# Transformer block with differential attention, dilated attention and gated feed-forward

A Trainium2 kernel in Tile, and a series of changes to it. Each change is traced through the code, then its result is given.

The kernel normalises the input, projects it, runs two attention branches, mixes them through gates and finishes with a convolved, gated feed-forward stage. Matmul operands are split into a high and a low float32r part by ScalarE and VectorE, and `mm3` adds three products into a PSUM bank. The value projection walks the 56 entries of `steps_v`, a block scheme of seven products per column half: `fetch_v` loads raw weights ahead, `ready_v` splits them, `step_v` multiplies, and `take_v` and `put_v` move the quarters to `v_d`. Between those steps the loop squares the rows for `rstd`, builds the rotary tables and reloads columns of `xT`. Tile derives the waits between conflicting accesses from the order of reads and writes in the code, and `behind_marks` adds queue-order edges behind chosen instructions.

## The inputs

The reference program's inputs, by name, type and shape:

~~~text
x: float32 [1, 1024, 1024]
positions: int32 [1, 1024]
pre_mix_g: float32 [1, 1024]
w_in: float32 [1, 1024, 8192]
diff_lambda: float32 [1, 4, 64]
diff_head_g: float32 [1, 128]
w_a_out: float32 [1, 512, 1024]
w_b_out: float32 [1, 512, 1024]
w_mix_out: float32 [1, 1024, 1024]
post_mix_g: float32 [1, 1024]
pre_ffn_g: float32 [1, 1024]
w_up: float32 [1, 1024, 5632]
conv_w: float32 [1, 3, 5632]
conv_b: float32 [1, 5632]
w_down: float32 [1, 2816, 1024]
post_ffn_g: float32 [1, 1024]
~~~

## The kernel

This version passes the check below. Parts that the changes do not touch are left out, as marked.

~~~python
import functools
import itertools
import math
from contextlib import ExitStack, contextmanager, nullcontext
import numpy as np
import concourse.bacc as bacc
import concourse.bass as bass
import concourse.tile as tile
from concourse import mybir
from concourse._compat import with_exitstack
from concourse.bass_utils import run_bass_kernel_spmd
from concourse.masks import make_identity
F32 = mybir.dt.float32
F32R = mybir.dt.float32r
I32 = mybir.dt.int32
AF = mybir.ActivationFunctionType
ALU = mybir.AluOpType
AX = mybir.AxisListType
PSUM = bass.MemoryType.PSUM
DRAM = bass.MemoryType.DRAM
P = 128
S = 1024
D = 1024
KC = D // P
AH, QK = 4, 64
BG, BH = 3, 4
DIL = (1, 4, 8)
FF = 2816
NF = FF // P
EPS = 1e-6
THETA = 10000.0
LAM_INIT = 0.8 - 0.6 * math.exp(0.0)
MAGIC = 12582912.0
# ... lines 34 to 36 left out
NEG = -1.0e30
FULL = 3
NH = NF // 2
AHEAD, T1_AT, LAST = 4, 5, 7
MIX_UNITS = {3: (0,), 4: (1,), 5: (2, 4), 6: (3, 5), 7: (6, 7)}
START_GATES, A_FILLS, B_GATES = 1, ("gpgg", "gpvgg", "wgpgg", "xgPVgg"), 3
SLOTS = 18
LEFT_PAD = 48
XT_BUFS, NORM_AT, ANGLES_AT, SINES_AT, TABLES_AT, STORE_AT = 6, 11, 21, 29, 34, {22: 0, 24: 3, 28: 2, 32: 1}
K_FIRST = (4, 0, 5, 1, 6, 2, 7, 3)
RSQRT_MAGIC = float(0x5F3759DF)
QA, KA, VA, QB, KB, VB, GT = 0, 512, 1024, 1536, 3072, 4608, 6144
# ... lines 49 to 57 left out
class Joined:
    def __init__(self, tiles):
        self.tiles = tiles
    def __getitem__(self, at):
        rows, cols = at
        n = cols.start // 512
        return self.tiles[n][rows, cols.start - n * 512 : cols.stop - n * 512]
@with_exitstack
def trunk(ctx: ExitStack, tc: tile.TileContext, a, out):
    nc = tc.nc
    dma = nc.sync.dma_start
    def open_pool(stack, name, bufs=1, side="left", **kw):
        if "space" not in kw:
            kw.update(side=side, reuse_waits="tile")
        return stack.enter_context(tc.tile_pool(name=name, bufs=bufs, **kw))
    edge = open_pool(ctx, "edge", side="right").tile([P, 24], F32, name="edge")
# ... lines 74 to 80 left out
    def psum(dt=F32, pool=acc, tag="acc"):
        return pool.tile([P, 512], dt, tag=tag, name=tag)
    raws_in = []
    def slot_w(pool=None, bufs=6):
        return [(pool or wpool).tile([P, 512], F32R, tag=t, name=n, bufs=bufs) for t, n in (("wh", "whi"), ("wl", "wlo"))]
    def load_raw(src, tag="raw", width=512, parts=1):
        raw = (raws_in[-1].tile([P, 512], F32, tag=tag, name="raw") if isinstance(tag, str) else tag)[:, :width]
        if src is None:
            return raw
        if parts > 1:
            for c in range(0, width, width // parts):
                dma(raw[:, c : c + width // parts], src[:, c : c + width // parts])
            return raw
        to = raw if src.dtype == F32 else raw.bitcast(I32)
        dma(to if len(src.shape) == 2 else to.rearrange("p (b c) -> p b c", c=src.shape[-1]), src)
        return raw
    def load_unit(src, pool=None, tag="w", bufs=3, scale=None):
        if pool:
            hi, lo = (pool.tile([P, 1024], F32R, tag=t, name=n, bufs=bufs) for t, n in zip(tag, ("whi", "wlo")))
        else:
            hi, lo = (Joined(t) for t in zip(*(slot_w() for _ in range(2))))
        for sl in halves():
            raw = load_raw(src[:, sl])
            if scale is None:
                split(hi[:, sl], lo[:, sl], raw)
            else:
                nc.scalar.activation(hi[:, sl], raw, AF.Copy, scale=scale)
                nc.vector.scalar_tensor_tensor(lo[:, sl], raw, scale, hi[:, sl].bitcast(F32), op0=ALU.mult, op1=ALU.subtract)
        return hi, lo
    def sub(eng, lo, src, hi):
        eng.tensor_tensor(lo, src, hi.bitcast(F32), op=ALU.subtract)
    def split(hi, lo, src, eng=None):
        nc.scalar.activation(hi, src, AF.Copy)
        sub(eng or nc.vector, lo, src, hi)
    def mm3(o, sh, sl, mh, ml, first, last, on=False):
        nc.tensor.matmul(o, sh, mh, start=first, stop=False, skip_group_check=on)
        nc.tensor.matmul(o, sl, mh, start=False, stop=False, skip_group_check=on)
        nc.tensor.matmul(o, sh, ml, start=False, stop=last, skip_group_check=on)
    def rsqrt(ss, n, pool, tag, eps=EPS):
        width = ss.shape[-1]
        v, y, w = (pool.tile([P, width], F32, tag=tag + c, name=tag + c) for c in "vyw")
        if isinstance(eps, float):
            nc.vector.tensor_scalar(v, ss, 1.0 / n, eps, op0=ALU.mult, op1=ALU.add)
        else:
            nc.vector.scalar_tensor_tensor(v, ss, 1.0 / n, eps, op0=ALU.mult, op1=ALU.add)
        nc.vector.tensor_scalar(y.bitcast(I32), v.bitcast(I32), -0.5, RSQRT_MAGIC, op0=ALU.mult, op1=ALU.add)
        f = 1.0
        for _ in range(3):
            if width == 1:
                nc.vector.tensor_scalar(w, y, y, v, op0=ALU.mult, op1=ALU.mult)
                nc.vector.tensor_scalar(y, w, -3.0 * f * f, y, op0=ALU.add, op1=ALU.mult)
            else:
                nc.vector.tensor_tensor(w, y, y, op=ALU.mult)
                nc.vector.tensor_tensor(w, w, v, op=ALU.mult)
                nc.vector.scalar_tensor_tensor(y, w, -3.0 * f * f, y, op0=ALU.add, op1=ALU.mult)
            f = -2.0 * f * f * f
        nc.vector.tensor_scalar(y, y, 1.0 / f, None, op0=ALU.mult)
        return y
    def rsqrt_row(x, y):
        v, r, w = (tiny.tile([P, 1], F32, tag="r1" + c, name="r1" + c) for c in "vyw")
# ... lines 141 to 149 left out
    def unscaled(g):
        nc.vector.tensor_scalar(g, g, -0.5 / D, None, op0=ALU.mult)
    def halves():
        return [slice(i * 512, (i + 1) * 512) for i in range(2)]
    ident = const.tile([P, P], F32, name="ident")
    make_identity(nc, ident)
    ones = const.tile([P, LEFT_PAD], F32, name="ones")
# ... lines 157 to 159 left out
    ghead = const.tile([P, 1], F32, name="ghead")
    tab_d = dram.tile([3, P, S], F32, name="tab_d")
    oa_d = dram.tile([AH, P, S], F32, name="oa_d")
    ob_d = dram.tile([BH, P, S], F32, name="ob_d")
    og_d = dram.tile([BH, BG, P, S], F32, name="og_d")
    st_d = dram.tile([BH, BG, 2, S], F32, name="st_d")
    e_d = dram.tile([BH, BG, S], F32, name="e_d")
    v_d = dram.tile([S, 2048], F32, name="v_d")
    gt_d = dram.tile([2 * KC, P, S], F32, name="gt_d")
    x2_d = dram.tile([S, D], F32, name="x2_d")
    c_d = dram.tile([NF, P, S], F32, name="c_d")
# ... lines 171 to 174 left out
    xh = xg.tile([P, KC, S], F32R, name="xh")
    xl = xg.tile([P, KC, S], F32R, name="xl")
# ... lines 177 to 187 left out
    def put_gate(i, sl, ps):
        t = rt.tile([P, 512], F32, tag="t2", name="gate")
        nc.vector.tensor_tensor(t, ps, rstd_row[:, sl], op=ALU.mult)
        nc.scalar.dma_start(gt_d[i][:, sl], t)
    def gate(i):
        return proj_t(GT + i * P, lambda half, sl, ps: put_gate(i, sl, ps))
    due, clock, marks = [], [0], {}
    @contextmanager
    def behind_marks():
        with ExitStack() as stack:
            for ins in marks.values():
                stack.enter_context(tc.issue_after(ins))
            yield
    def later(n, fn, ahead=30):
        due.append((clock[0] + n, fn, ahead))
        due.sort(key=lambda d: d[0])
    def do_due():
        _, fn, ahead = due.pop(0)
        with tc.high_priority(offset=ahead) if ahead else nullcontext():
            fn()
# ... lines 208 to 217 left out
    def rest_due(weight):
        n = len(due)
        while due:
            do_due()
            yield weight / n
# ... lines 223 to 240 left out
    rstd_row = open_pool(attn, "row", side="right").tile([P, S], F32, name="rstd_row")
# ... lines 242 to 244 left out
    t2, t3, t4 = ([xw0.tile([P, 4, 512], F32R, tag=n + p, name=n + p) for p in "hl"] for n in ("t2", "t3", "t4"))
# ... lines 246 to 248 left out
    def f32(v):
        return v.bitcast(F32)
    def tt(o, x, y, op=ALU.subtract):
        nc.vector.tensor_tensor(o, x, y, op=op)
    def slot(name, shape=(P, S), dt=F32R):
        return slots.tile(list(shape), dt, tag="slot", name=name, bufs=SLOTS)
    def new_tabs():
        return [tabs.tile([P, S], F32, tag=t, name=t) for t in ("cos", "sin")]
    def angles(pos, sin_of, cos_of, tmp):
        ang = tmp.tile([P, S], F32, tag="ang", name="ang")
        kk = tmp.tile([P, S], F32, tag="kk", name="kk")
        for sl, p in zip(halves(), pos):
            nc.vector.tensor_copy(ang[:, sl], p.bitcast(I32))
        nc.vector.tensor_scalar(ang, ang, cols[:, 0:1], None, op0=ALU.mult)
        for dst, off in ((sin_of, 0.0), (cos_of, 0.25)):
            nc.vector.tensor_scalar(kk, ang, 1.0 / (2 * math.pi), off, op0=ALU.mult, op1=ALU.add)
            nc.vector.tensor_scalar(kk, kk, MAGIC, -MAGIC, op0=ALU.add, op1=ALU.add)
            nc.vector.scalar_tensor_tensor(dst, kk, -C1, ang, op0=ALU.mult, op1=ALU.add)
            nc.vector.scalar_tensor_tensor(dst, kk, -C2, dst, op0=ALU.mult, op1=ALU.add)
            nc.vector.scalar_tensor_tensor(dst, kk, -C3, dst, op0=ALU.mult, op1=ALU.add)
            shift = off * 2 * math.pi
            nc.vector.tensor_scalar(dst, dst, 3.1415925 - shift, -3.1415925 - shift, op0=ALU.min, op1=ALU.max)
    def load_tabs(first, n):
        cos, sin = new_tabs()
        for q in range(P // n):
            to = slice(q * n, (q + 1) * n)
            dma(cos[to], tab_d[0][first : first + n])
            dma(sin[to], tab_d[1 if q % 2 else 2][first : first + n])
        return cos, sin
    nlam = const.tile([P, 1], F32, name="nlam")
    t1_raw = [tb.tile([P, 2, 512], F32, tag=t, name="t1") for t in ("kk", "ang")]
    def plus(out, x, g, y, op):
        nc.vector.scalar_tensor_tensor(out, x, g, y, op0=ALU.mult, op1=op)
    def split_x(k, sl, src):
        g = gpre[:, k : k + 1]
        nc.scalar.activation(xh[:, k, sl], src, AF.Copy, scale=g)
        plus(xl[:, k, sl], src, g, f32(xh[:, k, sl]), ALU.subtract)
    def sums_x(k, low, high):
        g1, g2 = gpre[:, k : k + 1], gpre[:, k + 4 : k + 5]
        e, o = (tb.tile([P, 2, 512], F32, tag=t, name=t) for t in ("sin", "cos"))
        nt1 = t1_raw[k // 2][:, k % 2]
        nc.scalar.activation(e[:, 0], low[:, 512:], AF.Copy, scale=g1)
        plus(nt1, low[:, :512], g1, e[:, 0], ALU.subtract)
        nc.scalar.activation(b12[0][:, k], nt1, AF.Copy, scale=-1.0)
        plus(b12[1][:, k], nt1, -1.0, f32(b12[0][:, k]), ALU.subtract)
        plus(o[:, 0], high[:, 512:], g2, nt1, ALU.add)
        split(t2[0][:, k], t2[1][:, k], o[:, 0])
        plus(e[:, 1], high[:, 512:], g2, e[:, 0], ALU.subtract)
        split(t3[0][:, k], t3[1][:, k], e[:, 1])
        plus(o[:, 1], high[:, :512], g2, o[:, 0], ALU.subtract)
        split(t4[0][:, k], t4[1][:, k], o[:, 1])
        split_x(k + 4, halves()[1], high[:, 512:])
    ssx = tb.tile([P, 8], F32, name="ssx")
    def norm_x(m):
        t = tb.tile([P, S], F32, tag=("sin", "cos")[m % 2], name="rows")
        dma(t, a["x"][m * P : (m + 1) * P])
        nc.scalar.activation(t, t, AF.Square, accum_out=ssx[:, m : m + 1])
        if m == 7:
            nc.vector.tensor_copy(rstd, rsqrt(ssx, D, tb, "rx"))
    def make_sines(*tab):
        nc.scalar.activation(tab[0], tab[0], AF.Sin)
        nc.scalar.activation(tab[1], tab[1], AF.Sin, bias=half_pi)
    def make_tables(*tab):
        spread = rstd_row.rearrange("p (m q) -> p m q", q=P)
        nc.vector.tensor_copy(spread, rstd.unsqueeze(2).to_broadcast([P, 8, P]))
        neg = tb.tile([P, S], F32, tag="kk", name="neg")
        for half, sl in enumerate(halves()):
            row = psum(F32, ps_s, "s")
            for b in range(4):
                nc.tensor.transpose(row[:, b * P : (b + 1) * P], spread[:, half * 4 + b], ident)
            nc.scalar.activation(rstd_row[:, sl], row, AF.Copy)
        for sl in halves():
            plus(neg[:, sl], tab[0][:, sl], -1.0, rstd_row[:, sl], ALU.mult)
            tt(tab[0][:, sl], tab[0][:, sl], rstd_row[:, sl], ALU.mult)
            tt(tab[1][:, sl], tab[1][:, sl], rstd_row[:, sl], ALU.mult)
        for t, to in zip((tab[1], tab[0], neg), tab_d):
            nc.gpsimd.dma_start(to, t)
    def lambda_scale():
        lv = load_raw(a["diff_lambda"].partition_broadcast(P), next(tags), 4 * QK)
        lp = load_raw(None, next(tags), 2 * QK).rearrange("p (a d) -> p a d", a=2)
        lv4 = lv.rearrange("p (a b d) -> p a b d", a=2, b=2)
        tt(lp, lv4[:, :, 0, :], lv4[:, :, 1, :], ALU.mult)
        ls, le = (tiny.tile([P, 2], F32, tag="mx", name="ls") for _ in range(2))
        nc.vector.tensor_reduce(ls, lp, axis=AX.X, op=ALU.add)
        nc.scalar.activation(le, ls, AF.Exp)
        tt(nlam, le[:, 1:2], le[:, 0:1])
        nc.vector.tensor_scalar(nlam, nlam, -LAM_INIT, None, op0=ALU.add)
    with ExitStack() as st_y:
        wv = open_pool(st_y, "wv")
        yv = open_pool(st_y, "yv")
        xs_of = {"p1": b11, "p2": b21, "p5": b12, "p6": t2, "p7": t3, "p4": t4, "p3": b22}
        steps_v = [(p, 0, k) for k in range(4) for p in ("p2", "p1")] + [("p2", 1, k) for k in range(4)]
        steps_v += [(p, i, k) for i in range(2) for p in ("p1", "p5", "p6", "p7", "p4", "p3") if i or p != "p1" for k in range(4)]
        wz = [t[:, k % 2] for t in [wv.tile([P, 2, 512], F32, tag=f"wz{i}", name="wz") for i in range(2)] for k in range(2)]
        ready, got_v = {}, {}
        tags = rt_tags = itertools.cycle(("raw", "t1", "t2"))
        def more_tags():
            for tag in itertools.cycle(("ang", "kk", "sin", "cos")):
                t = tb.tile([P, S], F32, tag=tag, name="raw")
                for sl in halves():
                    yield t[:, sl]
                    yield next(rt_tags)
        def new_y(name, pool=None):
            return [(pool or yv).tile([P, 512], F32, tag=f"y{name}{m}", name="yv") for m in range(4)]
        def fetch_v(n):
            p, i, k = steps_v[n]
            which = {"p1": ((0, 0),), "p2": ((0, 1),), "p5": ((1, 0), (1, 1)), "p6": ((0, 0),), "p7": ((0, 0), (1, 0)),
                     "p4": ((1, 1),), "p3": ((0, 1),)}[p]
            got_v[n] = [load_raw(a["w_v"][j * 4 + k][:, (2 * i + c) * 512 : (2 * i + c + 1) * 512], next(tags), parts=1 if n else 2)
                        for c, j in which]
        def ready_v(n, w=512):
            p, _, k = steps_v[n]
            raw = got_v.pop(n)
            src = wz[k] if p in ("p5", "p6", "p3") else raw[0]
            if p == "p5":
                tt(src, *raw, ALU.add)
            if p == "p6":
                tt(src, src, raw[0])
            if p == "p7":
                tt(src, *raw)
            if p == "p3":
                tt(src, raw[0], src)
            ready[n] = slot_w()
            for c in range(0, 512, w):
                split(*(t[:, c : c + w] for t in ready[n]), src[:, c : c + w])
        def take_v(p, i, m, ps):
            r0, r1 = (rstd[:, j * 4 + m : j * 4 + m + 1] for j in range(2))
            def copy(to, r):
                if i or p in ("p7", "p4"):
                    nc.scalar.activation(to, ps, AF.Copy, scale=r)
                else:
                    nc.scalar.activation(to, ps, AF.Copy)
            def add(to, r):
                if i:
                    plus(to, ps, r, to, ALU.add)
                else:
                    tt(to, ps, to, ALU.add)
            if p == "p2":
                nc.scalar.activation(quarter[0, i][m], ps, AF.Copy)
            if p == "p1":
                tt(quarter[0, i][m], ps, quarter[0, i][m], ALU.add)
            if p == "p6":
                copy(quarter[1, i][m], r1)
            if p == "p7":
                copy(quarter[3, i][m], r1)
            if p == "p4":
                copy(quarter[2, i][m], r0)
            if p == "p3":
                add(quarter[1, i][m], r1)
        def put_v(q, i, scale):
            c, j = q // 2, q % 2
            for m in range(4):
                y, tk = quarter[q, i][m], j * 4 + m
                if scale:
                    nc.vector.tensor_scalar(y, y, rstd[:, tk : tk + 1], None, op0=ALU.mult)
                nc.gpsimd.dma_start(v_d[tk * P : (tk + 1) * P, (2 * i + c) * 512 : (2 * i + c + 1) * 512], y)
        quarter = {(0, i): new_y(f"a{i}") for i in range(2)}
        banks, fifth = {}, {}
        def step_v(n):
            p, i, k = steps_v[n]
            x = xs_of[p]
            if p in ("p1", "p2", "p5") and k == 0:
                left = p == "p1"
                banks[left] = ([psum() for _ in range(3)] + [psum(F32, ps_o, "o")] if left else
                               [psum(F32, q, t) for q, t in ((ps_s, "s"), (pt, "pt")) for _ in range(2)])
            use = banks[p in ("p1", "p6", "p7", "p4")]
            wh, wl = ready.pop(n)
            for m in range(4):
                tk = slice(m * P, (m + 1) * P)
                mm3(use[m], x[0][:, k, tk], x[1][:, k, tk], wh, wl, k == 0 and p in ("p1", "p2", "p5"), k == 3, p in ("p6", "p7", "p4", "p3"))
            if k < 3:
                return
            with tc.high_priority(offset=80):
                for m in range(4):
                    take_v(p, i, m, use[m])
            if p == "p7":
                for m in range(4):
                    r, y = rstd[:, 4 + m : 5 + m], quarter[3, i][m]
                    plus(y, banks[False][m], r, y, ALU.add)
        with ExitStack() as st0:
            prep = open_pool(st0, "prep")
            xts = {}
            def load_x(j, half, parts=(512,)):
                if half == 0:
                    xts[j] = prep.tile([P, S], F32, tag="xt", name="xt", bufs=XT_BUFS)
                c = half * 512
                for w in parts:
                    dma(xts[j][:, c : c + w], a["xT"][K_FIRST[j]][:, c : c + w])
                    c += w
            zeros = f32(t4[1])[:, 0]
            nc.vector.memset(zeros[:, :256], 0.0)
            idle = psum(F32, pt, "pt")
            for _ in range(4):
                nc.tensor.matmul(idle[:, :256], zeros[:, :P], zeros[:, :256], start=True, stop=True)
            nc.scalar.activation(rstd[:, 0:1], ones[:, 0:1], AF.Copy)
            for j in range(KC):
                fetch_v(j)
# ... lines 446 to 452 left out
                for w in parts:
                    split_x(K_FIRST[j], slice(c, c + w), xts[j][:, c : c + w])
                    c += w
                if j:
                    ready_v(j)
                if j in (4, 6):
                    sums_x(j // 2 - 2, xts[j - 3], xts[j - 4])
            load_x(6, 1)
            load_x(7, 1)
            sums_x(2, xts[5], xts[4])
            dma(cols, a["cols"])
            dma(ghead, a["diff_head_g"])
# ... lines 465 to 469 left out
            for n in range(8, 10):
                ready_v(n)
            sums_x(3, xts[7], xts[6])
            for n in range(10, 12):
                ready_v(n)
        yw = open_pool(st_y, "yw")
        made, fetched, again = 12, 14, []
        quarter.update({(q, 0): new_y(f"b{q}", yw) for q in range(1, 4)})
        for n in range(8, len(steps_v)):
            p, i, k = steps_v[n]
            while fetched < min(n + (8 if n <= TABLES_AT else 10), len(steps_v)):
                fetch_v(fetched)
                fetched += 1
            while made < min(n + 5, len(steps_v)):
                ready_v(made)
                made += 1
            if 0 <= n - NORM_AT < 8:
                norm_x(n - NORM_AT)
            if n == NORM_AT + 8:
                lambda_scale()
            if n == TABLES_AT + 1:
                tags = more_tags()
            if n == ANGLES_AT:
                pos = [load_raw(a["positions"][sl].partition_broadcast(P), next(tags)) for sl in halves()]
                args = [tb.tile([P, S], F32, tag=n_, name=n_) for n_ in ("sin", "cos")]
                angles(pos, *args, tb)
            if n in STORE_AT:
                put_v(STORE_AT[n], 0, STORE_AT[n] < 2)
            if n == SINES_AT:
                make_sines(*args)
            if n == TABLES_AT:
                make_tables(*args)
            if (p, i, k) == ("p6", 1, 0):
                quarter[1, 1] = new_y("a0")
                quarter[3, 1] = new_y("b3", yw)
                quarter[2, 1] = new_y("b2", yw)
            step_v(n)
            if k == 3 and i and p in ("p1", "p7", "p4"):
                put_v({"p1": 0, "p7": 3, "p4": 2}[p], 1, p == "p1")
            if (p, i) == ("p5", 1):
                again.append(load_raw(a["xT"][k][:, 512:], next(tags)))
            if (p, i) == ("p7", 1):
                split_x(k, halves()[1], again[k])
        put_v(1, 1, False)
    st_v.close()
    tabs = open_pool(attn, "tabs", side="right")
# ... lines 516 to 528 left out
    def split_values(vs, res):
        with behind_marks():
            for v in vs:
                res.append(v_tiles())
                split(*res[-1], v)
    def rotated(ps, cos, sin, sl, quarter):
        t1 = rt.tile([P, 512], F32, tag="t1", name="t1")
        t2 = rt.tile([P, 512], F32, tag="t2", name="t2")
        for q in range(P // quarter):
            src, dst = slice((q ^ 1) * quarter, ((q ^ 1) + 1) * quarter), slice(q * quarter, (q + 1) * quarter)
            nc.scalar.activation(t1[dst], ps[src], AF.Copy)
        nc.vector.tensor_tensor(t2, ps, cos[:, sl], op=ALU.mult)
        nc.vector.tensor_tensor(t1, t1, sin[:, sl], op=ALU.mult)
        nc.vector.tensor_tensor(t2, t2, t1, op=ALU.add)
        return t2
    def v_tiles():
        return [slot(t, (P, 4, 256)) for t in ("vh", "vl")]
    def turned(blocks, pool, bufs):
        ps = psum(F32, pt, "pt")
        for n, t in enumerate(blocks):
            nc.tensor.transpose(ps[:, n * P : (n + 1) * P], t, ident)
        w = len(blocks) * P
        o = pool.tile([P, 2, 512], F32R, tag="pt", name="pt", bufs=bufs)
        split(o[:, 0, :w], o[:, 1, :w], ps[:, :w])
        return o[:, :, :w].rearrange("p t (n q) -> p t n q", q=P)
# ... lines 554 to 563 left out
    mask_a = wk_a.tile([P, 512], F32, name="mask_a")
# ... lines 565 to 571 left out
        def put_q(half, sl, ps):
            t = rotated(ps, cos_a, sin_a, sl, 32)
            nc.scalar.activation(q0[u, sl], t[u], AF.Copy)
            nc.scalar.activation(q1[v, sl], t[v], AF.Copy)
            nc.vector.tensor_tensor(q0[v, sl], t[u], q0[u, sl].bitcast(F32), op=ALU.subtract)
            nc.vector.tensor_tensor(q1[u, sl], t[v], q1[v, sl].bitcast(F32), op=ALU.subtract)
# ... lines 578 to 587 left out
    def attend_a(h, i, ops, vs, out_sb, pair):
        q0, q1, k0, k1, l0, l1 = ops
        scale = QK ** -0.5
        if i // 4 not in out_sb:
            out_sb[i // 4] = (wk_a.tile([P, 512], F32, tag="osb", name="osb", bufs=2),
                              tiny.tile([P, 4], F32, tag="eps4", name="eps4", bufs=2))
# ... lines 594 to 597 left out
        mx = tiny.tile([P, 2, 2], F32, tag="mx", name="mx")
        sc = []
        for c, (qq, kk, ll) in enumerate(((q0, k0, l0), (q1, k1, l1))):
            s_sb = wk_a.tile([P, S], F32, tag="s", name="s", bufs=4)
# ... lines 602 to 612 left out
        negm = tiny.tile([P, 2], F32, tag="negm", name="negm")
        nc.vector.tensor_scalar(negm, mx[:, :, 0], -scale, None, op0=ALU.mult)
        den = tiny.tile([P, 2], F32, tag="den", name="den")
# ... lines 616 to 619 left out
        rc = tiny.tile([P, 1], F32, tag="rc", name="rc")
        nc.vector.reciprocal(rc, den[:, 1:2])
        ratio = tiny.tile([P, 1], F32, tag="ratio", name="ratio")
# ... lines 623 to 631 left out
        def turn(g):
            t = turned([two[n][:, b * P : (b + 1) * P] for b, n in groups[g]], wk_a, 3)
            for b in {b for b, _ in groups[g]}:
                at = [x for x, (bb, _) in enumerate(groups[g]) if bb == b]
                ts[b] = t[:, :, at[0] : at[-1] + 1]
# ... lines 637 to 646 left out
        def do(*todo):
            def fn():
                for f, x in todo:
                    f(x)
            return fn
# ... lines 652 to 660 left out
    def head_norm(h, half, osb, eps4):
        sq = wk_a.tile([P, 512], F32, tag="hn", name="sq", bufs=1)
# ... lines 663 to 665 left out
        def sums():
            ps = psum(F32, ps_o, "o")
            for b in range(4):
                c, o = slice(b * P, (b + 1) * P), ps[:, b : b + 1]
                nc.tensor.matmul(o, sq[:, c], ones[:, 0:1], start=True, stop=True)
            r = rsqrt(ps[:, :4], P, tiny, "rh", eps4)
            spread.append(wk_a.tile([P, 4, P], F32, tag="hn", name="spread", bufs=1))
            nc.vector.tensor_copy(spread[0], r.unsqueeze(2).to_broadcast([P, 4, P]))
        def norm():
            rr = psum(F32, pt, "pt")
            for b in range(4):
                nc.tensor.transpose(rr[:, b * P : (b + 1) * P], spread[0][:, b], ident)
            nc.vector.tensor_tensor(osb, rr, osb, op=ALU.mult)
            dma(oa_d[h][:, cols], osb)
# ... lines 680 to 682 left out
    def gates(n):
        todo = [free_gates.pop(0) for _ in range(n)]
        return itertools.chain(*(gate(i) for i in todo)), 4 * n
    def run(gen):
        for _ in gen:
            pass
    tabs_b, wk_b = [], []
    def proj_b(g, h, res, between=None):
# ... lines 691 to 693 left out
        n = 512 // dil
        def put(hi, lo):
            def evacuate(half, sl, ps):
                t = rotated(ps, *tabs_b, sl, 64).rearrange("p (i r) -> p r i", r=dil)
                o, l = (t_.rearrange("p (r i) -> p r i", r=dil)[:, :, half * n : (half + 1) * n] for t_ in (hi, lo))
                nc.scalar.activation(o, t, AF.Copy)
                nc.vector.tensor_tensor(l, t, o.bitcast(F32), op=ALU.subtract)
            return evacuate
# ... lines 702 to 708 left out
    def once(fn):
        fn()
        yield 0
    got_b = {}
    def fetch_b(pair, g):
        got_b[pair, g] = fetch_values(DIL[g], 512 + g * 512 + pair * 256)
    def split_b(pair, g):
        split_values(got_b.pop((pair, g)), vs_b[pair, g])
    def a_weight(i):
        return i + 5 if i % 2 else i + 1
# ... lines 719 to 746 left out
    mask_b = wk_b[0].tile([P, 2 * P], F32, name="mask_b")
# ... lines 748 to 753 left out
    mask_2 = wk_b[0].tile([P, P], F32, name="mask_2")
# ... lines 755 to 758 left out
    def attend_b(g, h, jj, ops, vs, sbs):
        qh, ql, kh, kl = ops
        scale = P ** -0.5
        if jj == 0:
            sbs.append(wk_b[0].tile([P, S], F32, tag="osb", name="osb", bufs=1))
            sbs.append(tiny.tile([P, 2, 8], F32, tag="stat", name="stat", bufs=3))
# ... lines 765 to 777 left out
        s_sb = wk_b[0].tile([P, 512], F32, tag="bs", name="bs", bufs=2)
        mx = tiny.tile([P, 2], F32, tag="bmx", name="bmx")
# ... lines 780 to 797 left out
        def turn():
            t = turned([s_sb[:, c : c + P] for bs in blocks for _, _, c in bs], wk_b[0], 2)
            n = 0
            for bs in blocks:
                uses.append((bs[0][1], bs[0][0], bs[-1][0], t[:, :, n : n + len(bs)]))
                n += len(bs)
# ... lines 804 to 818 left out
    def store_b(g, h, osb, stat):
        dma(og_d[h, g], osb)
        to = st_d[h, g]
        if g == 2:
            for i in range(2):
                dma(to[i].rearrange("(i r) -> i r", r=8), stat[:, i])
        else:
            later(1, lambda: put_stats(g, to, stat))
    def put_stats(g, to, stat):
        n = 16 if g == 0 else 4
        ps = psum(F32, pt, "pt")[:n]
        rows = wk_b[0].tile([P, 512], F32, tag="rows", name="rows", bufs=1)[:n]
# ... lines 831 to 840 left out
    def merge(h, to=None):
        got = {}
        def load_stats():
            r = got["r"] = merges.tile([P, BG, 2, 8], F32, tag="mr", name="mr", bufs=2)
            side(r, st_d[h].rearrange("g a (p c) -> p g a c", c=8))
        def weigh():
            with behind_marks():
                weigh_now()
        def weigh_now():
            r = got["r"]
            nm, den = r[:, :, 0], r[:, :, 1]
            m = merges.tile([P, 8], F32, tag="mm", name="mm", bufs=2)
            nc.vector.tensor_tensor(m, nm[:, 0], nm[:, 1], op=ALU.min)
            nc.vector.tensor_tensor(m, m, nm[:, 2], op=ALU.min)
            e = merges.tile([P, BG, 8], F32, tag="me", name="me", bufs=2)
# ... lines 856 to 858 left out
            f = merges.tile([P, BG, 8], F32, tag="mf", name="mf", bufs=2)
# ... lines 860 to 866 left out
        def load(half):
            sl = halves()[half]
            wt = wk_b[0].tile([P, BG, 512], F32, tag="mw", name="mw", bufs=1)
            for g in range(BG):
                side(wt[:, g], e_d[h, g, sl].partition_broadcast(P))
            og = wk_b[0].tile([P, BG, 512], F32, tag="og", name="og", bufs=1)
            side(og, og_d[h].rearrange("g p s -> p g s")[:, :, sl])
            got[half] = wt, og
        def add(half):
            with behind_marks():
                add_now(half)
        def add_now(half):
# ... lines 879 to 882 left out
            o = wk_b[0].tile([P, 512], F32, tag="om", name="om", bufs=1)
# ... lines 884 to 888 left out
        def both():
            add(0)
            load(1)
# ... lines 892 to 897 left out
        def split_o():
            with behind_marks():
                split(o[0][h], o[1][h], t)
        later(n, split_o)
    ots = []
    def load_ots():
        for h in range(2):
            ots.append(slot("ot", dt=F32))
            dma(ots[h], oa_d[h])
# ... lines 907 to 933 left out
    ya = [ym.tile([P, S], F32, tag=f"y{d}", name=f"ya{d}") for d in range(KC)]
    mid_b = open_pool(st_o, "mid_b")
    ob += [[mid_b.tile([P, S], F32R, tag=f"{n}{h}", name=n) for h in range(BH)] for n in ("obh", "obl")]
# ... lines 937 to 959 left out
    def gate_slot():
        tag = next(first_gls, None)
        return tabs.tile([P, S], F32, tag=tag, name="gl") if tag else slot("gl", dt=F32)
# ... lines 963 to 975 left out
    mh = mixp.tile([P, KC, S], F32R, name="mh")
    ml = mixp.tile([P, KC, S], F32R, name="ml")
    uf = open_pool(st_x, "uf", side="right")
    psums = itertools.cycle([lambda: psum(), lambda: psum(F32, acc2, "acc2")])
    def any_psum():
        return next(psums)()
    with st2:
        wm = open_pool(st2, "wm", side="right")
        us = [None] * 8
        with st_o:
            gp = open_pool(st_o, "gates_b", side="right")
            def gate_tile():
                return gp.tile([P, S], F32, tag="gl", name="gl", bufs=4)
# ... lines 989 to 996 left out
        gpost = res.tile([P, D], F32, name="gpost", bufs=1)
        dma(gpost, a["post_mix_g"].partition_broadcast(P))
        unscaled(gpost)
        gpre2 = res.tile([P, D], F32, name="gpre2", bufs=1)
# ... lines 1001 to 1022 left out
        for m in range(8):
            tk = slice(m * P, (m + 1) * P)
            x2 = res.tile([P, D], F32, tag="x2", name="x2")
            dma(x2, a["x"][tk, :])
            hn = res.tile([P, D], F32, tag="hn", name="hn", bufs=3)
            sm = tiny.tile([P, 2], F32, tag="sm", name="sm")
# ... lines 1029 to 1045 left out
            s2 = tiny.tile([P, 1], F32, tag="ss1", name="ss2")
# ... lines 1047 to 1050 left out
        cw = uf.tile([P, 2 * NF + 4, 4], F32, name="cw")
        dma(cw[:, : 2 * NF], a["conv"])
        def new_u(pool=uf):
            u = pool.tile([P, 2 + S + 30], F32, tag="u", name="u", bufs=2)
            nc.gpsimd.memset(u[:, 0:2], 0.0)
            return u[:, : 2 + S]
# ... lines 1057 to 1077 left out
    def gated(f, us):
        cs = []
        for part, u in enumerate(us):
            col = f + part * NF
            c = cv.tile([P, S], F32, tag="c", name="c", bufs=3)
            nc.scalar.activation(c, u[:, 2:], AF.Identity, scale=cw[:, col, 2:3], bias=cw[:, col, 3:4])
            nc.vector.scalar_tensor_tensor(c, u[:, 1 : 1 + S], cw[:, col, 1:2], c, op0=ALU.mult, op1=ALU.add)
            nc.vector.scalar_tensor_tensor(c, u[:, 0:S], cw[:, col, 0:1], c, op0=ALU.mult, op1=ALU.add)
            cs.append(c)
        nc.scalar.activation(cs[0], cs[0], AF.Gelu_apprx_tanh)
        nc.vector.tensor_tensor(cs[0], cs[0], cs[1], op=ALU.mult)
        dma(c_d[f], cs[0])
    pieces = []
    def full(f):
        us = []
        for part in range(2):
            for uu in first_ups[part] if f == 0 else up(f, part):
                for _ in range(min(len(pieces), 3)):
                    pieces.pop(0)()
            us.append(uu)
        gated(f, us)
    b11, b12, b21, b22 = ([t[:, k, t_] for t in (mh, ml)] for k in ks for t_ in ts)
    raw_sums = {}
    def new_sum(name, x, ys, eng=None):
        t = raw_sums[name] = sums.tile([P, 4, 512], F32, tag=name, name=name)
        f = f32
        if isinstance(ys, list):
            d = sums.tile([P, 4, 512], F32, tag="d", name="d")
# ... lines 1106 to 1111 left out
    def split_sum(name, to=None):
        to = to or [xw.tile([P, 4, 512], F32R, tag=name + p, name=name + p) for p in "hl"]
        pieces.extend(functools.partial(split, *(t[:, k] for t in to), raw_sums[name][:, k]) for k in range(4))
        return to
    cv = open_pool(st_up, "cv", side="right")
    raw_of_a = {}
    with ExitStack() as st_s:
        sums = open_pool(st_s, "sums")
        full(0)
        new_sum("t1", b12, b11)
        new_sum("t3", b22, b12, nc.gpsimd)
        full(1)
        new_sum("t2", b22, raw_sums["t1"])
        new_sum("t4", b21, raw_sums["t2"])
        t3, t2, t4 = (split_sum(n) for n in ("t3", "t2", "t4"))
        for f in range(2, FULL):
            full(f)
        first_ws = {}
        for i, name in enumerate(("a11", "a12")):
            raw = raw_of_a[name] = load_raw(a["w_up"][2 * FULL][:, halves()[i]])
            first_ws[name] = slot_w()
            split(*first_ws[name], raw)
        t1 = split_sum("t1", b12)
        while pieces:
# ... lines 1136 to 1138 left out
    def weights(f, ws=(), a1=()):
        a11, a12 = a1 or (load_raw(a["w_up"][2 * f][:, sl]) for sl in halves())
        a21, a22 = (load_raw(a["w_up"][2 * f + 1][:, sl]) for sl in halves())
        ws = dict(ws)
        def put(name, src):
            if name not in ws:
                ws[name] = slot_w(wb if len(ws) % 2 else None)
                split(*ws[name], src)
        def combined(name, x, y, op):
            t = mid.tile([P, 512], F32, tag="s", name=name, bufs=4)
            nc.vector.tensor_tensor(t, x, y, op=op)
            return t
        put("a11", a11)
        put("a12", a12)
        s1 = combined("s1", a21, a22, ALU.add)
        s2 = combined("s2", s1, a11, ALU.subtract)
        put("s2", s2)
        put("s3", combined("s3", a11, a21, ALU.subtract))
        put("s1", s1)
        put("s4", combined("s4", a12, s2, ALU.subtract))
        put("a22", a22)
        return ws
    def seven(f, ws, early=()):
        us = [new_u(uf if f % 2 else mid) for _ in range(2)]
        c11, c12, c21, c22 = (u[:, 2 + h * 512 : 2 + (h + 1) * 512] for u in us for h in range(2))
        ops = dict(p1=("a11", b11), p6=("s2", t2), p2=("a12", b21), p7=("s3", t3), p5=("s1", t1), p4=("a22", t4), p3=("s4", b22))
        got = {}
        def made(p):
            if p not in got:
                w, x = ops[p]
                got[p] = any_psum()
                for k in range(4):
                    c = slice(k * P, (k + 1) * P)
                    mm3(got[p], ws[w][0][:, c], ws[w][1][:, c], x[0][:, k], x[1][:, k], k == 0, k == 3)
            return got[p]
        def plus(to, p, x):
            nc.vector.tensor_tensor(to, made(p), x, op=ALU.add)
        for p in early:
            made(p)
        nc.scalar.activation(c11, made("p1"), AF.Copy)
        plus(c22, "p6", c11)
        plus(c11, "p2", c11)
        plus(c21, "p7", c22)
        plus(c12, "p5", c22)
        plus(c22, "p5", c21)
        plus(c21, "p4", c21)
        plus(c12, "p3", c12)
        return us
    def g_at(i, j, f):
        return c_d[j * NH + f][:, halves()[i]]
    def w_at(j, k, f):
        return a["w_down"][j * NH + f][:, halves()[k]]
    operands = {}
    def put(step, *srcs):
        operands[step] = []
        for src in srcs:
            operands[step].append(next(places)())
            split(*operands[step][-1], src)
    places = iter([lambda: slot_w(early, 2), slot_w] * 2 + [slot_w] * 4)
    with tc.high_priority(offset=40):
        ws = weights(FULL, first_ws, raw_of_a.values())
    for f in range(FULL, NF):
        if f + 1 == NF:
            for i in range(AHEAD):
                put(i, load_raw(g_at(0, 0, i)), load_raw(w_at(0, 0, i)))
        following = weights(f + 1) if f + 1 < NF else None
        gated(f, seven(f, ws, ("p1", "p2", "p3") if f == FULL else ()))
        ws = following
    st_up.close()
    st_x.close()
    st_n = ExitStack()
    raws_in.append(open_pool(ctx, "raw_d", side="right", bufs=8))
    dw = open_pool(ctx, "dw", side="right")
    def row(name, stack, side):
        pool = open_pool(stack, name, side=side)
        return [pool.tile([P, 512], F32, tag=f"{name}{f}", name=name) for f in range(NH)]
# ... lines 1215 to 1219 left out
    gpost2 = yp.tile([P, D], F32, name="gpost2")
    ys = [yp.tile([P, D], F32, tag=f"y{m}", name="y") for m in range(8)]
    bv = row("bv", st_bv, "left")
    def around():
        for n in itertools.count():
            yield (lambda: slot_w(dw, 5)) if n % 11 < 5 else slot_w
    places = around()
    order = ("p1", "p5", "p6", "p7", "p3", "p2", "p4")
    steps = [(p, f) for p in order for f in range(NH)]
    raw_of = {}
    def load(n):
        p, f = steps[n]
        raw = raw_of[n] = []
        if p == "p1":
            dma(ax[f], g_at(0, 0, f))
            dma(by[f], w_at(0, 0, f))
        if p == "p5":
            raw += [load_raw(g_at(1, j, f)) for j in range(2)]
        if p == "p7":
            raw.append(load_raw(g_at(1, 0, f)))
        if p in ("p6", "p7", "p3"):
            raw.append(load_raw(w_at(1, 1, f)))
# ... lines 1242 to 1275 left out
    def product(n, m):
        p, f = steps[n]
        (gh, gl), (wh, wl) = operands[n]
        tk = slice(m * P, (m + 1) * P)
        nc.tensor.matmul(banks[m], gh[:, tk], wh, start=f == 0, stop=False)
        nc.tensor.matmul(banks[m], gl[:, tk], wh, start=False, stop=False)
        nc.tensor.matmul(banks[m], gh[:, tk], wl, start=False, stop=f == NH - 1)
# ... lines 1283 to 1300 left out
    def sum_squares(y, to):
        sq = norms.tile([P, 512], F32, tag="sq", name="sq", bufs=2)
        nc.scalar.activation(sq, y, AF.Square, accum_out=to)
    def load_x2(r):
        x2 = norms.tile([P, D], F32, tag="x2", name="x2", bufs=3)
        dma(x2, x2_d[r * P : (r + 1) * P, :])
        return x2
    r4 = []
    def norm_first():
        tt(s4[:, 0], s4[:, 0], s4[:, 1], ALU.add)
        r4.extend(rsqrt_row(s4[:, 0, m : m + 1], None) for m in range(4))
    def finish(m):
        x2 = load_x2(m)
        nc.vector.tensor_tensor(ys[m], ys[m], gpost2, op=ALU.mult)
        nc.vector.scalar_tensor_tensor(x2, ys[m], r4[m], x2, op0=ALU.mult, op1=ALU.add)
        dma(out[m * P : (m + 1) * P, :], x2)
    sums = [tiny.tile([P, 2], F32, tag="sm", name="sd") for _ in range(4)]
    prepared = loaded = 0
    def reach(n, upto, fn):
        while n < min(upto, len(steps)):
            fn(n)
            n += 1
        return n
    for n, (p, f) in enumerate(steps):
# ... lines 1325 to 1337 left out
            def wider():
                for n in range(16):
                    yield (lambda: slot_w(more, 5)) if n % 3 == 0 and n < 15 else next(old)
                yield from old
# ... lines 1342 to 1344 left out
        if p == "p2" and f == 0:
            st_az.close()
            norms = open_pool(ctx, "norms", side="right")
            s4 = norms.tile([P, 2, 4], F32, name="s4")
# ... lines 1349 to 1366 left out
    for m in range(4):
# ... lines 1368 to 1376 left out
        for sl in halves():
            nc.vector.scalar_tensor_tensor(x2[:, sl], ys[4 + m][:, sl], r, x2[:, sl], op0=ALU.mult, op1=ALU.add)
            dma(out[rows, sl], x2[:, sl])
def units(w, rows, cols):
    return np.ascontiguousarray(w.reshape(rows, P, cols).transpose(1, 0, 2)).reshape(P, rows * cols)
def layout(inp):
# ... lines 1383 to 1414 left out
def kernel(**inputs):
    arrays = layout(inputs)
    nc = bacc.Bacc("TRN2", target_bir_lowering=False, num_devices=1, dynamic_dma_scratch_size=1024)
    args = {k: nc.dram_tensor(f"in_{k}", v.shape, mybir.dt.from_np(v.dtype), kind="ExternalInput").ap()
            for k, v in arrays.items()}
    out = nc.dram_tensor("out_0", (S, D), F32, kind="ExternalOutput").ap()
# ... lines 1421 to 1425 left out
~~~

## The check

Each version is built for the chip and then run in the instruction-level simulator with its race detector on. The run must end, and the outputs must be finite and agree with the reference within bounds. A version can fail by a data race (a PSUM bank conflict among them), a semaphore race, a deadlock, NaN or inf, wrong values, a read of memory that it has not written, or a refusal by the build. The simulator fills memory that was never written with NaN and refuses most reads of bytes that still belong to an earlier tile. Tile gives a tile its slot at its first write; tiles of one tag take their slots in the order in which the code first writes them, while other ready work may be reordered; a deadlock over slots is found when the kernel is built.

## Change 1, to the kernel above

~~~diff
--- before.py
+++ after.py
@@ -42,7 +42,7 @@
 START_GATES, A_FILLS, B_GATES = 1, ("gpgg", "gpvgg", "wgpgg", "xgPVgg"), 3
 SLOTS = 18
 LEFT_PAD = 48
-XT_BUFS, NORM_AT, ANGLES_AT, SINES_AT, TABLES_AT, STORE_AT = 6, 11, 21, 29, 34, {22: 0, 24: 3, 28: 2, 32: 1}
+XT_BUFS, NORM_AT, ANGLES_AT, SINES_AT, TABLES_AT, STORE_AT = 6, 14, 25, 33, 34, {35: 0, 37: 3, 39: 2, 41: 1}
 K_FIRST = (4, 0, 5, 1, 6, 2, 7, 3)
 RSQRT_MAGIC = float(0x5F3759DF)
 QA, KA, VA, QB, KB, VB, GT = 0, 512, 1024, 1536, 3072, 4608, 6144
@@ -110,8 +110,9 @@
     def sub(eng, lo, src, hi):
         eng.tensor_tensor(lo, src, hi.bitcast(F32), op=ALU.subtract)
     def split(hi, lo, src, eng=None):
-        nc.scalar.activation(hi, src, AF.Copy)
+        copy = nc.scalar.activation(hi, src, AF.Copy)
         sub(eng or nc.vector, lo, src, hi)
+        return copy.ins
     def mm3(o, sh, sl, mh, ml, first, last, on=False):
         nc.tensor.matmul(o, sh, mh, start=first, stop=False, skip_group_check=on)
         nc.tensor.matmul(o, sl, mh, start=False, stop=False, skip_group_check=on)
@@ -299,24 +300,30 @@
         split(t4[0][:, k], t4[1][:, k], o[:, 1])
         split_x(k + 4, halves()[1], high[:, 512:])
     ssx = tb.tile([P, 8], F32, name="ssx")
+    rows_x = []
     def norm_x(m):
-        t = tb.tile([P, S], F32, tag=("sin", "cos")[m % 2], name="rows")
-        dma(t, a["x"][m * P : (m + 1) * P])
-        nc.scalar.activation(t, t, AF.Square, accum_out=ssx[:, m : m + 1])
-        if m == 7:
+        if m > 2:
+            t = rows_x[m - 3]
+            with behind_marks():
+                nc.scalar.activation(t, t, AF.Square, accum_out=ssx[:, m - 3 : m - 2])
+        if m < 8:
+            rows_x.append(tb.tile([P, S], F32, tag=("kk", "ang", "sin", "cos")[m % 4], name="rows"))
+            nc.gpsimd.dma_start(rows_x[m], a["x"][m * P : (m + 1) * P])
+        if m == 10:
             nc.vector.tensor_copy(rstd, rsqrt(ssx, D, tb, "rx"))
     def make_sines(*tab):
         nc.scalar.activation(tab[0], tab[0], AF.Sin)
         nc.scalar.activation(tab[1], tab[1], AF.Sin, bias=half_pi)
-    def make_tables(*tab):
+    def turn_norms():
         spread = rstd_row.rearrange("p (m q) -> p m q", q=P)
         nc.vector.tensor_copy(spread, rstd.unsqueeze(2).to_broadcast([P, 8, P]))
-        neg = tb.tile([P, S], F32, tag="kk", name="neg")
         for half, sl in enumerate(halves()):
             row = psum(F32, ps_s, "s")
             for b in range(4):
                 nc.tensor.transpose(row[:, b * P : (b + 1) * P], spread[:, half * 4 + b], ident)
             nc.scalar.activation(rstd_row[:, sl], row, AF.Copy)
+    def scale_tables(*tab):
+        neg = tb.tile([P, S], F32, tag="kk", name="neg")
         for sl in halves():
             plus(neg[:, sl], tab[0][:, sl], -1.0, rstd_row[:, sl], ALU.mult)
             tt(tab[0][:, sl], tab[0][:, sl], rstd_row[:, sl], ALU.mult)
@@ -370,11 +377,11 @@
                 tt(src, raw[0], src)
             ready[n] = slot_w()
             for c in range(0, 512, w):
-                split(*(t[:, c : c + w] for t in ready[n]), src[:, c : c + w])
+                marks["ACT"] = split(*(t[:, c : c + w] for t in ready[n]), src[:, c : c + w])
         def take_v(p, i, m, ps):
             r0, r1 = (rstd[:, j * 4 + m : j * 4 + m + 1] for j in range(2))
             def copy(to, r):
-                if i or p in ("p7", "p4"):
+                if i:
                     nc.scalar.activation(to, ps, AF.Copy, scale=r)
                 else:
                     nc.scalar.activation(to, ps, AF.Copy)
@@ -424,7 +431,10 @@
             if p == "p7":
                 for m in range(4):
                     r, y = rstd[:, 4 + m : 5 + m], quarter[3, i][m]
-                    plus(y, banks[False][m], r, y, ALU.add)
+                    if i:
+                        plus(y, banks[False][m], r, y, ALU.add)
+                    else:
+                        tt(y, banks[False][m], y, ALU.add)
         with ExitStack() as st0:
             prep = open_pool(st0, "prep")
             xts = {}
@@ -455,8 +465,8 @@
                     c += w
                 if j:
                     ready_v(j)
-                if j in (4, 6):
-                    sums_x(j // 2 - 2, xts[j - 3], xts[j - 4])
+                if j in (5, 7):
+                    sums_x(j // 2 - 2, xts[j - 4], xts[j - 5])
             load_x(6, 1)
             load_x(7, 1)
             sums_x(2, xts[5], xts[4])
@@ -483,22 +493,24 @@
             while made < min(n + 5, len(steps_v)):
                 ready_v(made)
                 made += 1
-            if 0 <= n - NORM_AT < 8:
+            if 0 <= n - NORM_AT < 11:
                 norm_x(n - NORM_AT)
-            if n == NORM_AT + 8:
+            if n == NORM_AT + 11:
                 lambda_scale()
-            if n == TABLES_AT + 1:
+            if n == TABLES_AT + 2:
+                scale_tables(*args)
+            if n == TABLES_AT + 4:
                 tags = more_tags()
             if n == ANGLES_AT:
                 pos = [load_raw(a["positions"][sl].partition_broadcast(P), next(tags)) for sl in halves()]
                 args = [tb.tile([P, S], F32, tag=n_, name=n_) for n_ in ("sin", "cos")]
                 angles(pos, *args, tb)
             if n in STORE_AT:
-                put_v(STORE_AT[n], 0, STORE_AT[n] < 2)
+                put_v(STORE_AT[n], 0, True)
             if n == SINES_AT:
                 make_sines(*args)
             if n == TABLES_AT:
-                make_tables(*args)
+                turn_norms()
             if (p, i, k) == ("p6", 1, 0):
                 quarter[1, 1] = new_y("a0")
                 quarter[3, 1] = new_y("b3", yw)
@@ -508,8 +520,9 @@
                 put_v({"p1": 0, "p7": 3, "p4": 2}[p], 1, p == "p1")
             if (p, i) == ("p5", 1):
                 again.append(load_raw(a["xT"][k][:, 512:], next(tags)))
-            if (p, i) == ("p7", 1):
-                split_x(k, halves()[1], again[k])
+            if (p, i) == ("p6", 1):
+                with behind_marks():
+                    split_x(k, halves()[1], again[k])
         put_v(1, 1, False)
     st_v.close()
     tabs = open_pool(attn, "tabs", side="right")
@@ -1150,6 +1163,8 @@
             return t
         put("a11", a11)
         put("a12", a12)
+        if f == FULL:
+            put("a22", a22)
         s1 = combined("s1", a21, a22, ALU.add)
         s2 = combined("s2", s1, a11, ALU.subtract)
         put("s2", s2)
@@ -1202,7 +1217,7 @@
             for i in range(AHEAD):
                 put(i, load_raw(g_at(0, 0, i)), load_raw(w_at(0, 0, i)))
         following = weights(f + 1) if f + 1 < NF else None
-        gated(f, seven(f, ws, ("p1", "p2", "p3") if f == FULL else ()))
+        gated(f, seven(f, ws, ("p1", "p2", "p4") if f == FULL else ()))
         ws = following
     st_up.close()
     st_x.close()
~~~

The change reschedules the norms, tables and quarter scaling, and moves the `split_x` of `again[k]` to `p6`, queued behind `marks["ACT"]`. Two things are to be checked: whether `p5` has finished with the second-half columns of `xh` and `xl` before `split_x` rewrites them, and whether each `again[k]` slot is freed without waiting on a `ready_v` split that needs it.

`xs_of` gives `b12` to `p5` alone, and the second-half `p5` steps are `n = 36` to 39. From `n = 40` the steps take `t2`, `t3`, `t4` and `b22`. `split_x(k, halves()[1], again[k])` is traced at `n = 40 + k`, after the `p5` matmuls of the same `k`, so Tile makes its writes to `xh` and `xl` wait for those reads. The weights of those matmuls come from `ready_v(36)` to `ready_v(39)`, made earlier. The columns are finished with.

At `n = 40 + k` the bound `n + 5` makes `ready_v(44 + k)` the mark. The fetch bound `n + 10` puts `fetch_v(44)` at `n = 35` and `fetch_v(45)` to `fetch_v(47)` at `n = 36` to 38, while `again[k]` is loaded at `n = 36 + k`. Each mark's raws are thus drawn before its `again[k]`. Slots of a tag go out in code order, so no mark waits for the slot that its `split_x` frees, and the slot of an earlier `again` hangs on an earlier mark. `fetch_v(48)`, drawn later, can take the slot of `again[0]` once `ready_v(44)` and that split have run.

Verdict: it passes the check.

Result: the version passed the check.

## Change 2, to the kernel above

~~~diff
--- before.py
+++ after.py
@@ -110,8 +110,9 @@
     def sub(eng, lo, src, hi):
         eng.tensor_tensor(lo, src, hi.bitcast(F32), op=ALU.subtract)
     def split(hi, lo, src, eng=None):
-        nc.scalar.activation(hi, src, AF.Copy)
+        copy = nc.scalar.activation(hi, src, AF.Copy)
         sub(eng or nc.vector, lo, src, hi)
+        return copy.ins
     def mm3(o, sh, sl, mh, ml, first, last, on=False):
         nc.tensor.matmul(o, sh, mh, start=first, stop=False, skip_group_check=on)
         nc.tensor.matmul(o, sl, mh, start=False, stop=False, skip_group_check=on)
@@ -299,11 +300,16 @@
         split(t4[0][:, k], t4[1][:, k], o[:, 1])
         split_x(k + 4, halves()[1], high[:, 512:])
     ssx = tb.tile([P, 8], F32, name="ssx")
+    rows_x = []
     def norm_x(m):
-        t = tb.tile([P, S], F32, tag=("sin", "cos")[m % 2], name="rows")
-        dma(t, a["x"][m * P : (m + 1) * P])
-        nc.scalar.activation(t, t, AF.Square, accum_out=ssx[:, m : m + 1])
-        if m == 7:
+        if m > 2:
+            t = rows_x[m - 3]
+            with behind_marks():
+                nc.scalar.activation(t, t, AF.Square, accum_out=ssx[:, m - 3 : m - 2])
+        if m < 8:
+            rows_x.append(tb.tile([P, S], F32, tag=("kk", "ang", "sin", "cos")[m % 4], name="rows"))
+            nc.gpsimd.dma_start(rows_x[m], a["x"][m * P : (m + 1) * P])
+        if m == 10:
             nc.vector.tensor_copy(rstd, rsqrt(ssx, D, tb, "rx"))
     def make_sines(*tab):
         nc.scalar.activation(tab[0], tab[0], AF.Sin)
~~~

The change rewrites `norm_x` to load rows into four tags through the GpSimd queue, square each row three calls later, and compute `rstd` at `m == 10`. Two things are to be checked: whether the tags `kk` and `ang` are free of `t1_raw` when the rows take them, and whether the loop's calls to `norm_x` fill all of `ssx` and `rstd` before `rstd` is read.

`t1_raw` holds `kk` and `ang`. `sums_x` writes `nt1` there and reads it for `b12` and `o`, and `sums_x(3, xts[7], xts[6])` stands before the loop that starts at `n = 8`. The rows are first written by `nc.gpsimd.dma_start` from `n = 11`. A tile's release depends on all its accessors, so the rows wait for those reads. That place holds.

The loop keeps `if 0 <= n - NORM_AT < 8` with `NORM_AT` at 11, so `m` runs from 0 to 7. Squares happen at `m = 3` to 7 and fill columns 0 to 4 of `ssx`; rows 5 to 7 are loaded and not squared. The write of `rstd` sits under `if m == 10`, which `m` does not reach.

The warm-up `nc.scalar.activation(rstd[:, 0:1], ...)` leaves column 0 alone written. In `make_tables` the copy into `spread` reads all eight columns, seven unwritten. Its input has no other write to wait for, so Tile can issue it ahead of the `put_v` and `p7` readers, which wait for quarters and PSUM.

Verdict: it reads memory that it has not written, or goes out of bounds.

Result: the version read memory that it had not written, or went out of bounds.

~~~text
RuntimeError: Attempt to read data for sbuf tensor edge_58 (id: 6) accessed memory that's partially uninitialized
~~~

## Change 3, on top of change 1

~~~diff
--- before.py
+++ after.py
@@ -381,7 +381,7 @@
         def take_v(p, i, m, ps):
             r0, r1 = (rstd[:, j * 4 + m : j * 4 + m + 1] for j in range(2))
             def copy(to, r):
-                if i:
+                if i or p in ("p7", "p4"):
                     nc.scalar.activation(to, ps, AF.Copy, scale=r)
                 else:
                     nc.scalar.activation(to, ps, AF.Copy)
@@ -431,10 +431,7 @@
             if p == "p7":
                 for m in range(4):
                     r, y = rstd[:, 4 + m : 5 + m], quarter[3, i][m]
-                    if i:
-                        plus(y, banks[False][m], r, y, ALU.add)
-                    else:
-                        tt(y, banks[False][m], y, ALU.add)
+                    plus(y, banks[False][m], r, y, ALU.add)
         with ExitStack() as st0:
             prep = open_pool(st0, "prep")
             xts = {}
~~~

The change applies `rstd` again when `take_v` copies `p7` and `p4` and when the `p7` sum is added, for both values of `i`. Two things are to be checked: whether every column of `rstd` read there is written before the first-half `p7` step, and whether each quarter is multiplied by `rstd` exactly once before `put_v` stores it in `v_d`.

In the version it starts from, `NORM_AT` is 14 and `norm_x` is called for `m = 0` to 10, at `n = 14` to 24. The write `nc.vector.tensor_copy(rstd, ...)` belongs to `m == 10`, so it is traced at `n = 24`. The first-half `p7` steps are `n = 20` to 23, and `step_v(23)`, with `k = 3`, calls `take_v`. With this diff `copy(quarter[3, i][m], r1)` uses `scale=r`, where `r1` is `rstd[:, 4 + m : 5 + m]`.

Only column 0 of `rstd` has been written by then, in the warm-up copy from `ones`. Tile follows code order, so the write at `n = 24` waits for this read instead of feeding it, and the `high_priority` block does not alter that. The ScalarE copy for `m = 0` reads column 4, which holds nothing written.

A second fault lies behind it. `put_v(STORE_AT[n], 0, True)` scales the first-half quarters 3 and 2 again, giving `rstd` squared. Those stores stand at `n = 37` and 39, after the unwritten read.

Verdict: it reads memory that it has not written, or goes out of bounds.

Result: the version read memory that it had not written, or went out of bounds.

~~~text
RuntimeError: Attempt to read data for sbuf tensor edge_58 (id: 6) accessed memory that's uninitialized
~~~

## Change 4, on top of change 1

~~~diff
--- before.py
+++ after.py
@@ -465,8 +465,8 @@
                     c += w
                 if j:
                     ready_v(j)
-                if j in (5, 7):
-                    sums_x(j // 2 - 2, xts[j - 4], xts[j - 5])
+                if j in (4, 6):
+                    sums_x(j // 2 - 2, xts[j - 3], xts[j - 4])
             load_x(6, 1)
             load_x(7, 1)
             sums_x(2, xts[5], xts[4])
@@ -493,13 +493,11 @@
             while made < min(n + 5, len(steps_v)):
                 ready_v(made)
                 made += 1
-            if 0 <= n - NORM_AT < 11:
+            if 0 <= n - NORM_AT < 8:
                 norm_x(n - NORM_AT)
-            if n == NORM_AT + 11:
+            if n == NORM_AT + 8:
                 lambda_scale()
-            if n == TABLES_AT + 2:
-                scale_tables(*args)
-            if n == TABLES_AT + 4:
+            if n == TABLES_AT + 1:
                 tags = more_tags()
             if n == ANGLES_AT:
                 pos = [load_raw(a["positions"][sl].partition_broadcast(P), next(tags)) for sl in halves()]
~~~

The change moves two `sums_x` calls one iteration earlier, narrows the `norm_x` window to eight steps, removes the `scale_tables` call, and advances `lambda_scale` and `more_tags`. Two things are to be checked: whether the calls to `norm_x` square all eight rows and write `rstd` before its readers, and whether `tab_d` holds the tables scaled by `rstd_row` before `load_tabs` reads it.

`NORM_AT` is 14, and the window `0 <= n - NORM_AT < 8` calls `norm_x` with `m = 0` to 7, at `n = 14` to 21. The square of row `m - 3` happens under `if m > 2`, so only rows 0 to 4 reach `ssx`; rows 5, 6 and 7 are loaded and left. The write of `rstd` is under `if m == 10`, outside the window. What `rstd` holds is column 0, from the warm-up `nc.scalar.activation(rstd[:, 0:1], ones[:, 0:1], AF.Copy)`.

First-half `take_v` copies use no scale, so the first reader in the code is `turn_norms()` at `n = 34`. Its VectorE copy into `spread` broadcasts all eight columns of `rstd`, and columns 1 to 7 were not written. The read touches unwritten bytes of that tile.

`tab_d` is a second fault. The deleted `scale_tables(*args)` held the `nc.gpsimd.dma_start(to, t)` that fills it, so `load_tabs` would load unwritten DRAM. That comes later: `load_tabs` takes tiles from `tabs`, opened after this loop.

Verdict: it reads memory that it has not written, or goes out of bounds.

Result: the version read memory that it had not written, or went out of bounds.

~~~text
RuntimeError: Attempt to read data for sbuf tensor edge_58 (id: 6) accessed memory that's partially uninitialized
~~~
